# A change to a kernel

A Trainium2 kernel in raw Bass. Each change is traced through the code before it is run; then its result is given, and at the end why.

## The inputs

From the reference program:

~~~python
D_MODEL = 2048
BATCH = 1
SEQ = 256
DEPTH = 1
DEC_BATCH = 1
DEC_SEQ = 32
PAST_LEN = 256
CHUNK = 64
Q_BLOCK = 128
ROPE_THETA = 500000.0
EPS = 1e-6
A_HEADS = 8
A_KV_HEADS = 2
A_HEAD_DIM = 128
A_ROT = A_HEAD_DIM // 4
A_WIDTH = A_HEADS * A_HEAD_DIM
IDX_HEADS = 16
IDX_DIM = 64
IDX_ROT = IDX_DIM // 4
TOPK_MAX = 256
B_HEADS = 8
Q_LORA = 512
KV_LORA = 512
NOPE_DIM = 128
ROPE_DIM = 64
V_DIM = 128
B_WIDTH = B_HEADS * V_DIM
SPLIT_SIZES = (A_WIDTH, A_KV_HEADS * A_HEAD_DIM, A_KV_HEADS * A_HEAD_DIM, A_WIDTH,
               IDX_HEADS * IDX_DIM, IDX_DIM, IDX_HEADS,
               Q_LORA, KV_LORA, ROPE_DIM, B_WIDTH, 2 * D_MODEL)
PROJ_WIDTH = sum(SPLIT_SIZES)
kernel_name = 'dsa_mla_gated_hybrid_stream_step'
_drawn_inputs = setup_inputs
def setup_inputs(seed: int = 0) -> dict:
    key = jax.random.key(seed)
    ks = jax.random.split(key, 20)
    f32 = jnp.float32
    nrm = lambda k, shape, s: jax.random.normal(k, shape, f32) * s
    return {
        'x_prompt': nrm(ks[0], (BATCH, SEQ, D_MODEL), 1.0),
        'x_sample': nrm(ks[1], (DEC_BATCH, DEC_SEQ, D_MODEL), 1.0),
        'cache_a_k': nrm(ks[2], (DEPTH, DEC_BATCH, PAST_LEN, A_KV_HEADS, A_HEAD_DIM), 1.0),
        'cache_a_v': nrm(ks[3], (DEPTH, DEC_BATCH, PAST_LEN, A_KV_HEADS, A_HEAD_DIM), 1.0),
        'cache_idx_k': nrm(ks[4], (DEPTH, DEC_BATCH, PAST_LEN, IDX_DIM), 1.0),
        'cache_mla_ckv': nrm(ks[5], (DEPTH, DEC_BATCH, PAST_LEN, KV_LORA), 1.0),
        'cache_mla_krope': nrm(ks[6], (DEPTH, DEC_BATCH, PAST_LEN, ROPE_DIM), 1.0),
        'norm_g': 1.0 + nrm(ks[7], (DEPTH, D_MODEL), 0.01),
        'w_in': nrm(ks[8], (DEPTH, D_MODEL, PROJ_WIDTH), D_MODEL ** -0.5),
        'w_uq': nrm(ks[9], (DEPTH, Q_LORA, B_HEADS, NOPE_DIM + ROPE_DIM), Q_LORA ** -0.5),
        'q_norm_g': 1.0 + nrm(ks[10], (DEPTH, Q_LORA), 0.01),
        'kv_norm_g': 1.0 + nrm(ks[11], (DEPTH, KV_LORA), 0.01),
        'w_uk': nrm(ks[12], (DEPTH, KV_LORA, B_HEADS, NOPE_DIM), KV_LORA ** -0.5),
        'w_uv': nrm(ks[13], (DEPTH, KV_LORA, B_HEADS, V_DIM), KV_LORA ** -0.5),
        'w_o_a': nrm(ks[14], (DEPTH, A_WIDTH, D_MODEL), A_WIDTH ** -0.5),
        'w_o_b': nrm(ks[15], (DEPTH, B_WIDTH, D_MODEL), B_WIDTH ** -0.5),
        'w_out': nrm(ks[16], (DEPTH, D_MODEL, D_MODEL), D_MODEL ** -0.5),
        'final_g': 1.0 + nrm(ks[17], (D_MODEL,), 0.01),
    }
def setup_inputs(seed=0):
    import zlib
    import numpy as np
    out = dict(_drawn_inputs(seed))
    spreads = {}
    factors = {'cache_mla_krope': 3.687,
     'norm_g': 5.558,
     'q_norm_g': 8.0,
     'kv_norm_g': 5.511,
     'final_g': 5.651}
    for name, (base, spread) in spreads.items():
        noise = np.random.default_rng([zlib.crc32(name.encode()), seed]).standard_normal(out[name].shape)
        drawn = base * np.exp(spread * noise) if base else spread * noise
        out[name] = __import__('jax').numpy.asarray(drawn.astype(out[name].dtype))
    for name, factor in factors.items():
        out[name] = (out[name] * factor).astype(out[name].dtype)
    return out
~~~

## The kernel

This version passes the check below. Parts that the changes do not touch are left out, as marked.

~~~python
from contextlib import ExitStack
import numpy as np
import concourse.bass as bass
from concourse import mybir
F32 = mybir.dt.float32
F32R = mybir.dt.float32r
ALU = mybir.AluOpType
ACT = mybir.ActivationFunctionType
AX_X = mybir.AxisListType.X
P = 128
D_MODEL = 2048
SEQ, DEC, PAST = 256, 32, 256
NTOK = DEC + SEQ
NKEY = PAST + NTOK
# ... lines 15 to 21 left out
LORA = 512
KD = D_MODEL // P
KL = LORA // P
KH = KD // 2
# ... lines 26 to 29 left out
A_SCALE = A_DIM ** -0.5
B_SCALE = (NOPE + ROPE) ** -0.5
COL_AQ, COL_AK, COL_AV, COL_AGATE, COL_IQ, COL_IK, COL_IW, COL_CQ, COL_CKV, COL_KR, COL_BGATE, COL_MG, PROJ = (
    0, 1024, 1280, 1536, 2560, 3584, 3648, 3664, 4176, 4688, 4752, 5776, 9872)
TOK = [(SEQ, DEC), (0, P), (P, P)]
NEW = PAST
PROMPT = PAST + DEC
ORDERED = [(PAST + DEC, 0, SEQ), (PAST, SEQ, DEC)]
ASKED = slice(CHUNK, NTOK)
QUARTER = KD // 4
PARTS = [(0, 2), (2, 2), (4, 2), (6, 2), (8, 4), (12, 4)]
WARM = 10
# ... lines 42 to 47 stand in the diff
STEP_FILL_A = 2 * G_FILL_A
STEP_UQ = 2 * G_FILL_B
STEP_UKT = STEP_UQ + 4
STEP_UK = STEP_UKT + 2
STEP_UV = STEP_UK + 2
STEP_FILL_B = STEP_UV + 2
LATE = STEP_FILL_B - STEP_UQ
STEP_UVR = STEP_FILL_B + 8
STEP_MG = STEP_UVR + 2
STEP_GATE = STEP_MG + 16
STEP_Y = STEP_GATE + 16
STEP_OUT = STEP_Y + 16
# ... lines 60 to 62 left out
def pieces_done(q):
    return 5 if q in (2 * STEP_UK, 2 * STEP_MG) else 1
# ... lines 65 to 68 left out
def piece_cols(q):
    if STEP_UQ <= q // 2 < STEP_UKT:
        return slice(768 * (q % 2), 768 * (q % 2) + 768)
    return slice(1024 * (q % 2), 1024 * (q % 2) + 1024)
def small_cols(k, n):
    first = 1024 * (k % KH // QUARTER) + P * (k % QUARTER)
    return slice(first, first + P * n)
# ... lines 76 to 78 left out
class Tally:
    def __init__(self, sem):
        self.sem, self.n, self.it, self.per = sem, 0, None, 0
    def add(self, ins):
        ins.then_inc(self.sem, 1)
# ... lines 84 to 88 left out
        self.it, self.per, self.start = it, per, self.n
    def leave(self, turns):
        assert self.n - self.start == self.per, (self.n - self.start, self.per)
# ... lines 92 to 102 left out
def filling(turn, units, filled):
    left = FILLING - filled
    return range(filled + turn * left // (units + 1), filled + (turn + 1) * left // (units + 1)) if turn >= 0 else ()
# ... lines 106 to 109 left out
UK_BANKS = (0, 2, 3, 1)
# ... lines 111 to 117 left out
    run = len(IDX_UNITS) // 4
# ... lines 119 to 125 left out
def hybrid_layer(nc, d):
# ... lines 127 to 134 left out
    w_out = rows(d["w_out"], KD)
    ctx = ExitStack()
    with ctx:
        def sem(name):
            return ctx.enter_context(nc.semaphore(name))
        def at(name, shape, offset, dtype=F32):
            t = nc.alloc_sbuf_tensor_at(name, shape, dtype, offset=offset)
            end = offset + 4 * int(np.prod(shape[1:]))
            assert end <= nc.sbuf_usable_end, (name, end)
            return t, end
        def row(start, *parts):
            made = []
            for name, shape, *dtype in parts:
                t, start = at(name, shape, start, *dtype)
                start = -(-start // 32) * 32
                made.append(t)
            return (*made, start)
        (norm_g, x_hi, x_lo, small_t, raw, w_hi, w_lo, ident, ones, rope_tab, lora_g, small_u, x_rstd, o_base) = row(
            -(-nc.sbuf_base // 64) * 64,
            ("norm_g_sb", [P, KD]), ("x_hi", [P, KD, NTOK], F32R), ("x_lo", [P, KD, NTOK], F32R), ("small_t", [P, 16]),
            ("raw", [P, RAW, 2048]),
            ("w_hi", [P, 2, 2048], F32R), ("w_lo", [P, 2, 2048], F32R), ("ident_sb", [P, P]), ("ones", [P, P]),
            ("rope_sb", [P, 6, NTOK]), ("lora_g", [P, 2, KL]), ("small_u", [P, 12]),
            ("x_rstd", [P, 1, NTOK]))
        ss, var, root, rstd = (small_t[:, 4 * i:4 * i + 4] for i in range(4))
        mx, neg_mx, sum_p, inv_p = (small_u[:, 3 * i:3 * i + 3] for i in range(4))
        o_t, arena = at("o_t", [P, 16, NTOK], o_base)
        z_stage, z_shuf, z_cos, sq_z, lat_var, lat_r, _ = row(
# ... lines 163 to 168 stand in the diff
        kr_t, _ = at("kr_t", [P, 2, NKEY], arena)
        x_t, _ = at("x_t", [P, KD, NTOK], at_y)
        x_sq, x_ss, x_var, x_root, w_iw, w_iwg, d_end = row(at_x, ("x_sq", [P, KD, NTOK]), ("x_ss", [P, NTOK]), ("x_var", [P, NTOK]),
                                               ("x_root", [P, NTOK]), ("w_iw", [P, KD, IDX_HEADS]),
                                               ("w_iwg", [P, KD, 32]))
        assert d_end <= at_y
        probs_a, probs_ta, aq_t, ka_t, va_past, kv_tok, work, at_l = row(
            at_y, ("probs_a", [P, AHEAD + 2, PAST + DEC]), ("probs_ta", [P, 2, 3, P]),
            ("aq_t", [P, 8, NTOK]), ("ka_t", [P, A_KV, NKEY]), ("va_past", [P, 2, 256]), ("kv_tok", [P, 3, 512]),
            ("work", [P, 3, PAST + DEC]))
        cq_hi, cq_lo, ckv_tok, iw_tok, top8, iw_four, sel, _ = row(
            at_l, ("cq_hi", [P, KL, NTOK], F32R), ("cq_lo", [P, KL, NTOK], F32R), ("ckv_tok", [P, 3, LORA]),
            ("iw_tok", [P, 3, IDX_HEADS]), ("top8", [P, 2, 8]), ("iw_four", [P, 4]),
            ("sel", [P, IDX_HEADS]))
        ckv_past, score, s_end = row(at_y, ("ckv_past", [P, KL, PAST]), ("score", [P, 3, PAST + DEC]))
        relu_ring, _ = at("relu_ring", [P, 4, 512], at_l)
        iq_t, _ = at("iq_t", [P, 8, NTOK], at_f)
        lora_z, _ = at("lora_z", [P, 2, KL, NTOK], at_f)
        ik_t, ik_z, kr_swap, iw_q, _ = row(at_x, ("ik_t", [P, NKEY]), ("ik_z", [P, NTOK]), ("kr_swap", [P, NTOK]),
                                           ("iw_q", [P, NTOK]))
        ckv_hi, ckv_lo, _ = row(at_x, ("ckv_hi", [P, KL, NKEY], F32R), ("ckv_lo", [P, KL, NKEY], F32R))
        probs_b, probs_tb, p_end = row(at_x, ("probs_b", [P, AHEAD + 1, PAST + DEC]), ("probs_tb", [P, 2, 3, P]))
        assert p_end <= at_f - 32 * NTOK
# ... lines 192 to 194 left out
        vb, v_end = at("vb", [P, 2, 1024], at_v)
        qr_swap, at_q = at("qr_swap", [P, 4, NTOK], at_v)
        q_abs, q_end = at("q_abs", [P, 2, LORA], at_q)
        assert max(v_end, q_end) <= at_l
        qa_hi, qa_lo, o_abs, a_end = row(at_l, ("qa_hi", [P, 2, KL, P], F32R), ("qa_lo", [P, 2, KL, P], F32R),
                                         ("o_abs", [P, 2, P]))
        o_lat, _ = at("o_lat", [P, 2, KL, P], at_l)
        assert a_end <= at_l + 32 * NTOK
        ckv_old, _ = at("ckv_old", [P, 2, LORA], at_l + 32 * NTOK + 4 * LORA)
        merge_g, _ = at("merge_g", [P, 32, NTOK], at_f - 32 * NTOK)
# ... lines 205 to 208 left out
        h_tok, _ = at("h_tok", [P, 3, D_MODEL], at_f - 32 * NTOK)
        final_g, h_sum, h_sq, h_ss, _ = row(
            at_y + 64 * NTOK, ("final_g_sb", [P, D_MODEL]), ("h_sum", [P, 2, 3, 512]), ("h_sq", [P, 512]),
            ("h_ss", [P, 3, 5]))
        m_s, _ = at("m_s", [P, KD, DEC], arena)
        ps = ctx.enter_context(nc.psum_tensor("ps", [P, 8, 512], F32))
        small = ps[:, 4, 0:NTOK]
        def pair(n):
            return ps[:, 2 * (n % 2):2 * (n % 2) + 2, 0:NTOK]
        def tokens_of(group):
            return ASKED if G_IQ <= group < G_AK else slice(0, NTOK)
        def z_slot(group):
# ... lines 221 to 226 stand in the diff
        small_landed = [sem(f"small_landed{i}") for i in range(len(PARTS))]
        hi_begun, lo_begun = sem("hi_begun"), sem("lo_begun")
        halves_cleared = sem("halves_cleared")
        rope_landed, lora_g_landed = sem("rope_landed"), sem("lora_g_landed")
        consts_landed, past_landed, va_landed = sem("consts_landed"), sem("past_landed"), sem("va_landed")
        ckv_past_landed, res_landed, fg_landed = sem("ckv_past_landed"), sem("res_landed"), sem("fg_landed")
        xsq_done, xss_done, xsum_ready, xvar_done, xroot_done = (
            sem(n) for n in ("xsq_done", "xss_done", "xsum_ready", "xvar_done", "xroot_done"))
        xhi_done, xlo_done = sem("xhi_done"), sem("xlo_done")
        small_copied, roped, tr_ready, tr_copied = (sem(n) for n in ("small_copied", "roped", "tr_ready", "tr_copied"))
        idx_ready, relu_done, idx_added = sem("idx_ready"), sem("relu_done"), sem("idx_added")
        sq_done, sumsq_ready, lat_var_done, lat_root_done, lat_normed = (
            sem(n) for n in ("sq_done", "sumsq_ready", "lat_var_done", "lat_root_done", "lat_normed"))
        lat_hi, lat_lo, past_lat_hi, past_lat_lo, tok_ready, tok_copied = (
            sem(n) for n in ("lat_hi", "lat_lo", "past_lat_hi", "past_lat_lo", "tok_ready",
                             "tok_copied"))
        h_weighted, h_rstd, h_ready_act = sem("h_weighted"), sem("h_rstd"), sem("h_ready_act")
        h_ready_pool = sem("h_ready_pool")
        ones_set, h_cleared, gate_mixed = sem("ones_set"), sem("h_cleared"), sem("gate_mixed")
        scores_ready, scores_read, neg_ready, p_ready, pn_ready = (
            sem(n) for n in ("scores_ready", "scores_read", "neg_ready", "p_ready", "pn_ready"))
        pt_ready, pt_copied, o_ready, o_copied = (sem(n) for n in ("pt_ready", "pt_copied", "o_ready", "o_copied"))
        uq_ready, uq_copied, q_roped = sem("uq_ready"), sem("uq_copied"), sem("q_roped")
        qabs_ready, qabs_copied, qat_ready, qa_hi_done, qa_lo_done = (
            sem(n) for n in ("qabs_ready", "qabs_copied", "qat_ready", "qa_hi_done", "qa_lo_done"))
        ckv_old_landed, oabs_ready, oabs_copied, oabs_turned = (
            sem(n) for n in ("ckv_old_landed", "oabs_ready", "oabs_copied", "oabs_turned"))
        uk_ready, uk_copied, uv_ready, uv_copied = (sem(n) for n in ("uk_ready", "uk_copied", "uv_ready", "uv_copied"))
        gate_ready, gate_used, gated_hi_done, gated_lo_done = (
            sem(n) for n in ("gate_ready", "gate_used", "gated_hi_done", "gated_lo_done"))
        y_read, m_done, merge_done = sem("y_read"), sem("m_done"), sem("merge_done")
        raw_read, rows_ready, h_added, h_squared, h_ready = (
            sem(n) for n in ("raw_read", "rows_ready", "h_added", "h_squared", "h_ready"))
        h_var_done, h_root_done = sem("h_var_done"), sem("h_root_done")
        pads_cleared, probs_padded, sq_added = sem("pads_cleared"), sem("probs_padded"), sem("sq_added")
        quarters_moved, unasked_cleared = sem("quarters_moved"), sem("unasked_cleared")
        iw_landed, iw_cleared, iw_weighted, iw_ready, first_landed = (
            sem(n) for n in ("iw_landed", "iw_cleared", "iw_weighted", "iw_ready", "first_landed"))
        ident_landed, idx_out = sem("ident_landed"), sem("idx_out")
        cos_done, selected, masks_copied = sem("cos_done"), sem("selected"), sem("masks_copied")
        dve_self = sem("dve_self")
        kv_out, ckv_out, y_out = sem("kv_out"), sem("ckv_out"), sem("y_out")
# ... lines 269 to 274 stand in the diff
                dst = raw[:, k0 // KH, small_cols(k0, n)].rearrange("p (k n) -> p k n", k=n)
                sp.dma_start(dst, d["w_small"][:, k0:k0 + n, :]).then_inc(small_landed[i], 16)
                sp.dma_start(x_t[:, k0:k0 + n, :], d["x_t"][:, k0:k0 + n, :]).then_inc(x_landed[i], 16)
            def load(step, src, it=0, part=slice(0, 2048)):
                if step - RAW in DIRECT and isinstance(it, int):
# ... lines 280 to 287 stand in the diff
                with sp.Fori(0, turns) as it:
                    for j in range(4):
                        load(steps_of(group) + j, w_in[:, KH * (j % 2):KH * (j % 2) + KH,
                                                       bass.ds(it * 512 + (col + 256 * (j // 2)), 256)], it)
            for j in range(8):
                col = COL_IQ + 256 * (j // 2)
                if j < 2:
                    sp.wait_ge(x_landed[len(PARTS) - 3 + j], 16)
                if j == 0:
                    for p, done in enumerate((first_landed, raw_landed[2])):
                        dst = raw[:, 2, 1024 * p:1024 * p + 1024].rearrange("p (k n) -> p k n", k=PIECE)
                        sp.dma_start(dst, w_in[:, PIECE * p:PIECE * p + PIECE, col:col + 256]).then_inc(done, 16)
                    continue
                load(steps_of(G_IQ) + j, w_in[:, KH * (j % 2):KH * (j % 2) + KH, col:col + 256])
            for j in range(4):
                col = COL_AK + 256 * (j // 2)
                load(STEP_AK + j, w_in[:, KH * (j % 2):KH * (j % 2) + KH, col:col + 256])
# ... lines 305 to 307 left out
            for j in range(4):
                load(STEP_UQ + j, w_uq[:, :, 384 * j:384 * j + 384], part=slice(0, 4 * 384))
            for j in range(2):
                load(STEP_UKT + j, d["w_ukt"][:, 4 * j:4 * j + 4, :])
            for j in range(2):
                load(STEP_UK + j, w_uk[:, :, 512 * j:512 * j + 512])
            for j in range(2):
                load(STEP_UV + j, w_uv[:, :, 512 * j:512 * j + 512])
            load_w_in(G_FILL_B, 2, COL_MG + P * merge_tile(G_FILL_B))
            for j in range(2):
                load(STEP_UVR + j, w_uv[:, :, 512 * j:512 * j + 512])
            for j in range(4):
                col = COL_MG + P * merge_tile(G_MG) + 256 * (j // 2)
                load(STEP_MG + j, w_in[:, KH * (j % 2):KH * (j % 2) + KH, col:col + 256])
            load_w_in(G_MG + 2, 3, COL_MG + P * merge_tile(G_MG + 2))
            load_w_in(G_GATE, 2, COL_AGATE)
            load_w_in(G_GATE + 4, 2, COL_BGATE)
            with sp.Fori(0, 4) as it:
                for j in range(4):
# ... lines 327 to 333 stand in the diff
                (t0, n) = TOK[tt]
                if by_act:
                    sp.wait_ge(h_ready_act, count)
                elif count == 0:
                    sp.wait_ge(h_ready_pool, 1)
                else:
                    sp.wait_ge(h_ready, count)
                cols = slice(part * D_MODEL // parts, (part + 1) * D_MODEL // parts)
                dst = d["y_sample"] if tt == 0 else d["y_prompt"][t0:t0 + n, :]
                sp.dma_start(dst[:, cols], h_tok[0:n, tt, cols]).then_inc(y_out, 16)
            sp.wait_ge(y_out, 8 * 16)
        @block.gpsimd
        def _(pool):
# ... lines 347 to 424 left out
            pool.wait_ge(lat_normed, 2 * KL)
# ... lines 426 to 441 left out
        def _(pe):
            def three(out, hi, lo, x_h, x_l, first, last):
                nc.tensor.matmul(out, hi, x_h, start=first, stop=False)
                nc.tensor.matmul(out, hi, x_l, start=False, stop=False)
                return nc.tensor.matmul(out, lo, x_h, start=False, stop=last)
            def weights(step, k):
                cols = 1536 if STEP_UQ <= step < STEP_UKT else 2048
                return [w[:, step % 2, 0:cols].rearrange("p (k n) -> p k n", k=k) for w in (w_hi, w_lo)]
            def tile_part(step, group, half, m, ks, x_h, x_l):
                hi, lo = weights(step, KH)
                cols, t = slice(m * P, (m + 1) * P), tokens_of(group)
                for k in ks:
                    last = three(pair(group)[:, m, t], hi[:, k, cols], lo[:, k, cols], x_h[:, KH * half + k, t],
                                 x_l[:, KH * half + k, t], half == 0 and k == 0, half == 1 and k == KH - 1)
                return last
            def half_group(step, group, half, x_h, x_l, it=0, between=None):
                for p in range(2):
                    if p and between:
                        between()
                    pe.wait_ge(lo_done, 2 * (step + RAW * it) + p + 1)
                    ks = range(PIECE * p, PIECE * p + PIECE)
                    tile_part(step, group, half, 0, ks, x_h, x_l)
                    tile_part(step, group, half, 1, ks, x_h, x_l).then_inc(step_done, 1)
            def fill(first_group, part):
                for i in part:
# ... lines 467 to 472 left out
                    if i % KH == 0:
                        pe.wait_ge(lo_done, 2 * steps_of(group) + piece + 1)
                    last = tile_part(steps_of(group) + half, group, half, m, [PIECE * p + k], x_hi, x_lo)
                    if i % KH == KH - 1:
                        last.then_inc(step_done, 1)
# ... lines 478 to 499 left out
            for k in range(KD):
# ... lines 501 to 505 left out
                elif k in (2, QUARTER + 2, KH, KH + QUARTER):
                    pe.wait_ge(lo_done, k // QUARTER + 1)
                pe.wait_ge(xlo_done, k + 1)
                hi, lo = (w[:, half, small_cols(k, 1)] for w in (w_hi, w_lo))
                last = three(small, hi, lo, x_hi[:, k, :], x_lo[:, k, :], k == 0, k == KD - 1)
                if k % QUARTER == QUARTER - 1:
                    last.then_inc(step_done, 1)
# ... lines 513 to 527 left out
            for i in range(IDX_PIECES):
# ... lines 529 to 534 left out
                for u in units_after(i)[::2]:
# ... lines 536 to 539 left out
                    for j, h in enumerate(heads):
                        for odd in range(2):
                            rows64 = slice(64 * odd, 64 * odd + 64)
# ... lines 543 to 568 left out
            pe.wait_ge(lat_normed, 2 * KL)
            pe.wait_ge(past_lat_lo, 2)
            for k in range(KL):
                last = nc.tensor.transpose(ps[0:DEC, 4, k * P:(k + 1) * P], lora_z[:, 1, k, SEQ:NTOK], ident[:])
            last.then_inc(tok_ready, 1)
            def scores(u):
# ... lines 575 to 578 left out
                if branch == "B" and kind == 0:
                    for k in range(KL):
                        three(ps[:, bank, 0:nk], qa_hi[:, h, k, :], qa_lo[:, h, k, :], ckv_hi[:, k, 0:nk], ckv_lo[:, k, 0:nk],
# ... lines 582 to 603 left out
            def values(u):
# ... lines 605 to 612 left out
                if branch == "B" and kind == 0:
                    for k in range(KL):
                        cols = slice(k * P, (k + 1) * P)
# ... lines 616 to 649 left out
            for j in range(4):
                step = STEP_UQ + j
                pe.wait_ge(lo_done, 2 * step + 2)
                hi, lo = weights(step, KL)
                for i in range(3):
# ... lines 655 to 659 left out
                    for k in range(KL):
                        cols = slice(i * P, (i + 1) * P)
                        last = three(ps[:, (n + 2) % 4, 0:NTOK], hi[:, k, cols], lo[:, k, cols], cq_hi[:, k, :], cq_lo[:, k, :], k == 0, k == KL - 1)
                    last.then_inc(uq_ready, 1)
            pe.wait_ge(uq_copied, 11)
            for j in range(2):
                step = STEP_UKT + j
                pe.wait_ge(raw_landed[step % RAW], landed(step))
                turned = raw[:, step % RAW, :].rearrange("p (h n) -> p h n", h=4)
# ... lines 669 to 672 left out
            def turn_q_abs():
                pe.wait_ge(qabs_copied, 2)
                for j in range(2):
                    for k in range(KL):
                        last = nc.tensor.transpose(ps[:, 6 + j, k * P:(k + 1) * P], q_abs[:, j, k * P:(k + 1) * P], ident[:])
                    last.then_inc(qat_ready, 1)
            prompt = slice(PROMPT, PROMPT + SEQ)
            for h in range(B_HEADS):
                step = STEP_UK + h // 4
                if h % 4 == 0:
                    pe.wait_ge(lo_done, 2 * step + 2)
                if h == 3:
                    pe.wait_ge(uq_copied, 12)
                elif h >= 4:
                    pe.wait_ge(uk_copied, h - 3)
                hi, lo = weights(step, KL)
                cols = slice((h % 4) * P, (h % 4 + 1) * P)
                for k in range(KL):
                    last = three(ps[:, UK_BANKS[h % 4], 0:SEQ], hi[:, k, cols], lo[:, k, cols], ckv_hi[:, k, prompt],
                                 ckv_lo[:, k, prompt], k == 0, k == KL - 1)
                last.then_inc(uk_ready, 1)
                if h == 1:
                    turn_q_abs()
            for n in range(4):
                step, w = STEP_UV + n // 2, n % 2
                if w == 0:
                    pe.wait_ge(lo_done, 2 * step + 2)
# ... lines 700 to 710 stand in the diff
            pe.wait_ge(ckv_old_landed, 16)
            attention(N_A, len(UNITS), G_FILL_B, 0)
            for j in range(2):
                step = STEP_UVR + j
                pe.wait_ge(raw_landed[step % RAW], landed(step))
                raw_uv = raw[:, step % RAW, :].rearrange("p (k n) -> p k n", k=KL)
                for k in range(KL):
                    for i in range(4):
                        last = nc.tensor.matmul(ps[DEC * i:DEC * i + DEC, 4 + j, 0:P], o_lat[:, j, k, DEC * i:DEC * i + DEC],
                                                raw_uv[:, k, P * i:P * i + P], start=k == 0, stop=k == KL - 1)
                        if k == i == 0:
                            last.then_inc(step_done, 2)
# ... lines 723 to 729 left out
            def branch_out(step, group, b, it=0):
                if isinstance(it, int) and group == 0:
# ... lines 732 to 734 left out
                hi, lo = weights(step, KH)
                for p in range(2):
                    pe.wait_ge(lo_done, 2 * (step + RAW * it) + p + 1)
                    for m in range(2):
                        for k in range(PIECE * p, PIECE * p + PIECE):
                            cols = slice(m * P, (m + 1) * P)
                            last = three(ps[:, 2 - 2 * b + m, 0:NTOK], hi[:, k, cols], lo[:, k, cols],
                                         og_hi[:, 8 * b + k, :], og_lo[:, 8 * b + k, :], k == 0, k == KH - 1)
                    last.then_inc(step_done, 1)
# ... lines 744 to 750 left out
            def half_rows_out(b, s, p, tt, cols, bank, first, clears=True):
                step, (t0, n) = STEP_OUT + 4 * b + s, TOK[tt]
                hi, lo = (w[:, :, cols] for w in weights(step, 4))
                out = ps[:, bank, first:first + 256]
                for i in (2 * p, 2 * p + 1):
                    k = 4 * s + i
                    nc.tensor.matmul(out, m_hi[:, k, t0:t0 + n], hi[:, i, :], start=clears and k == 0, stop=False,
                                     skip_group_check=True)
                    nc.tensor.matmul(out, m_hi[:, k, t0:t0 + n], lo[:, i, :], start=False, stop=False,
                                     skip_group_check=True)
                    last = nc.tensor.matmul(out, m_lo[:, k, t0:t0 + n], hi[:, i, :], start=False, stop=k == KD - 1,
                                            skip_group_check=True)
                return last
            def rows_out(b, s, p, tt):
# ... lines 765 to 775 stand in the diff
                last.then_inc(raw_read, 1)
            for b in range(4):
                if b >= 2:
                    pe.wait_ge(h_added, 3 * (b - 1))
# ... lines 780 to 787 stand in the diff
                        if s == 3 and p == 1:
                            last.then_inc(rows_ready, 1)
                        if b == 3:
                            half_rows_out(b, s, p, 2, *LAST_HALVES[0], 0)
                            last = half_rows_out(b, s, p, 2, *LAST_HALVES[1], 0)
# ... lines 793 to 799 stand in the diff
                        pe.wait_ge(lo_done, 2 * (STEP_OUT + 12 + s) + p + 1)
                        last = rows_out(3, s, p, 1) if part is None else half_rows_out(3, s, p, 2, *part, 0)
                last.then_inc(rows_ready, 1)
        @block.scalar
        def _(act):
            def piece_hi(q, it=0):
# ... lines 806 to 815 stand in the diff
            def to_stage(group):
                act.wait_ge(step_done, 2 * steps_of(group) + 4)
                if group == G_SMALL:
                    nc.scalar.copy(z_stage[:, 0, 0, :], small)
                    nc.scalar.copy(z_stage[0:ROPE, 0, 1, :], small[ROPE:2 * ROPE, :]).then_inc(pair_read, 1)
                    return
                if group == G_AQ:
                    act.wait_ge(pair_read, G_AQ)
                if group >= G_AQ:
                    act.wait_ge(stage_used, max(rotated_before(group) - 1, G_AK + 1))
                elif group >= G_IQ + 3:
                    act.wait_ge(stage_used, group - 3)
                t = tokens_of(group)
                nc.scalar.copy(z_slot(group)[:, :, t], pair(group)[:, :, t]).then_inc(pair_read, 1)
# ... lines 830 to 833 left out
            for i, (k0, n) in enumerate(PARTS):
                cols = small_cols(k0, n)
                act.wait_ge(small_landed[i], 16)
                nc.scalar.copy(w_hi[:, k0 // KH, cols], raw[:, k0 // KH, cols])\
                    .then_inc(hi_begun if i in (0, 2) else hi_done, 1)
# ... lines 839 to 844 left out
            for half in range(2):
                split_hi(2 + half)
                ks = slice(KH * half, KH * half + KH)
                nc.scalar.activation(x_sq[:, ks, :], x_t[:, ks, :], ACT.Square).then_inc(xsq_done, 1)
            to_stage(G_SMALL)
            for g in range(G_IQ, G_AK):
                for p in range(4):
# ... lines 852 to 857 left out
                    if g == G_IQ + 1 and p == 1:
                        for a, b in ((0, 32), (32, 0)):
                            nc.scalar.copy(kr_swap[a:a + 32, :], z_stage[b:b + 32, 0, 1, :]).then_inc(small_copied, 1)
# ... lines 861 to 881 left out
            for g in range(G_CQ, G_AQ):
# ... lines 883 to 885 left out
                if g == G_CQ + 1:
                    act.wait_ge(idx_added, len(IDX_UNITS))
                    for c in range(1, 4):
                        nc.scalar.copy(relu_ring[0:DEC, c, 0:PAST + DEC], score[DEC * c:DEC * c + DEC, 0, :])                            .then_inc(quarters_moved, 1)
                b = (g - G_CQ) // 2
                if g == G_CQ + 1:
                    for tt, (_, n) in enumerate(TOK):
                        act.wait_ge(tr_ready, 2 + tt)
                        nc.scalar.copy(kv_tok[0:n, tt, 256:512], ps[0:n, 4 + tt, 0:256]).then_inc(tr_copied, 1)
                if g == G_CQ + 2:
# ... lines 896 to 898 left out
                    for c in range(2):
                        cols = slice(2 * c, 2 * c + 2)
                        nc.scalar.copy(ckv_hi[:, cols, 0:PAST], ckv_past[:, cols, :]).then_inc(past_lat_hi, 1)
# ... lines 902 to 906 left out
            for g in range(G_AQ, G_FILL_A):
                split_hi(2 * g + 2)
                if g == G_FILL_A - 1:
                    act.wait_ge(lat_normed, 2 * KL)
                    nc.scalar.copy(cq_hi[:], lora_z[:, 0, :, :]).then_inc(lat_hi, 1)
                    for to, t0, n in ORDERED:
                        last = nc.scalar.copy(ckv_hi[:, :, to:to + n], lora_z[:, 1, :, t0:t0 + n])
# ... lines 914 to 922 left out
            nc.scalar.copy(ckv_tok[0:DEC, 0, :], ps[0:DEC, 4, :]).then_inc(tok_copied, 1)
# ... lines 924 to 936 left out
            def copy_turned(u):
# ... lines 938 to 943 left out
                last = nc.scalar.copy(probs_t[:, u % 2, 0:full, :],
                                      ps[:, 6, 0:full * P].rearrange("p (j q) -> p j q", j=full))
                if full < len(tiles):
                    nk = tiles[full][1]
                    last = nc.scalar.copy(probs_t[0:nk, u % 2, full, :], ps[0:nk, 6, full * P:(full + 1) * P])
# ... lines 949 to 962 left out
            def attention(first, end, group, filled):
                def part(turn):
                    return filling(turn, end - first, filled)
# ... lines 966 to 973 left out
                for turn in range(end - first - 1, end - first + 1):
                    next_hi(group, part(turn))
                for turn in range(end - first - 3, end - first + 1):
                    tanh_of(group, part(turn))
# ... lines 978 to 981 left out
            for j in range(4):
                for i in range(2):
                    n = 3 * j + i
                    act.wait_ge(uq_ready, n + 1)
                    nc.scalar.copy(qn_t[:, 2 * j + i, :], ps[:, (n + 2) % 4, 0:NTOK]).then_inc(uq_copied, 1)
                bank = (3 * j + 4) % 4
                act.wait_ge(uq_ready, 3 * j + 3)
                nc.scalar.sem_inc(step_done, 2)
# ... lines 990 to 993 left out
                nc.scalar.copy(qr_z[:, j, :], ps[:, bank, 0:NTOK])
                for a, b in ((0, 32), (32, 0), (64, 96), (96, 64)):
                    last = nc.scalar.copy(qr_swap[a:a + 32, j, :], ps[b:b + 32, bank, 0:NTOK])
                last.then_inc(uq_copied, 1)
            split_hi(STEP_UK + 1)
            for h in range(B_HEADS):
                act.wait_ge(uk_ready, h + 1)
                nc.scalar.copy(kb_t[:, h, :], ps[:, UK_BANKS[h % 4], 0:SEQ]).then_inc(uk_copied, 1)
                if h == 1:
                    for j in range(2):
                        act.wait_ge(qat_ready, j + 1)
                        nc.scalar.copy(qa_hi[:, j, :, :], ps[:, 6 + j, :].rearrange("p (k q) -> p k q", k=KL))\
                            .then_inc(qa_hi_done, 1)
                if h % 4 == 3:
                    nc.scalar.sem_inc(step_done, 6 if h == 3 else 2)
                    split_hi(STEP_UV + h // 4)
            for half in range(2):
                act.wait_ge(uv_ready, 2 * half + 2)
                nc.scalar.sem_inc(step_done, 2)
# ... lines 1013 to 1025 left out
            def gate_tanh(group, it=0):
                act.wait_ge(pair_read, group + 1 + 2 * it)
                if not (isinstance(it, int) and group < G_GATE + 2):
# ... lines 1029 to 1031 left out
            def gated_hi(group, it=0):
                act.wait_ge(gate_used, group - G_GATE + 1 + 2 * it)
                nc.scalar.copy(og_hi[:, bass.ds(it * 4 + 2 * (group - G_GATE), 2), :], gate_x[:, group % 2, :, :])\
# ... lines 1035 to 1068 left out
            def normalise_out(tt, part, parts):
                n, cols = TOK[tt][1], slice(part * D_MODEL // parts, (part + 1) * D_MODEL // parts)
                nc.scalar.activation(h_tok[0:n, tt, cols], h_tok[0:n, tt, cols], ACT.Copy,
                                     scale=rstd[0:n, tt:tt + 1]).then_inc(h_ready_act, 1)
            for half in range(2):
                split_hi(STEP_OUT + half)
            nc.scalar.activation(root[:, 3:4], ones[:, 0:1], ACT.Sqrt)
            for n in range(2, 16):
                split_hi(STEP_OUT + n)
# ... lines 1078 to 1082 left out
            root_of(slice(0, 2), 1)
            normalise_out(1, 0, 2)
            normalise_out(0, 0, 2)
            for half in range(2):
                act.wait_ge(h_added, 12 + half)
                act.wait_ge(h_squared, 11 + half)
                cols = slice(256 * half, 256 * half + 256)
                nc.scalar.activation(h_sq[:, cols], h_sum[:, 1, 2, cols], ACT.Square,
                                     accum_out=h_ss[:, 2, 3 + half:4 + half]).then_inc(h_squared, 1)
            root_of(slice(2, 3), 2)
            for part in (1, 3):
                normalise_out(2, part, 4)
        @block.vector
        def _(dve):
            own = Tally(dve_self)
            def settled(ins):
                dve.wait_ge(dve_self, own.add(ins))
# ... lines 1100 to 1106 stand in the diff
                for p in range(2):
                    piece_lo(2 * step + p, it)
            def refine(r, v, t):
                settled(nc.vector.tensor_tensor(t, r, r, ALU.mult))
                settled(nc.vector.tensor_tensor(t, t, v, ALU.mult))
                settled(nc.vector.tensor_scalar(t, t, -0.5, 1.5, ALU.mult, ALU.add))
                settled(nc.vector.tensor_tensor(r, r, t, ALU.mult))
            dve.wait_ge(consts_landed, 16)
            for i, (k0, n) in enumerate(PARTS):
                half, cols = k0 // KH, small_cols(k0, n)
                if i in (0, 2):
                    dve.wait_ge(hi_begun, i // 2 + 1)
                else:
                    dve.wait_ge(hi_done, k0 // QUARTER + 1)
                nc.vector.tensor_tensor(w_lo[:, half, cols], raw[:, half, cols], w_hi[:, half, cols].bitcast(F32),
                                        ALU.subtract).then_inc(lo_begun if i in (0, 2) else lo_done, 1)
# ... lines 1123 to 1127 left out
            def halve(first, n):
                a, b = slice(first, first + n), slice(first + n, first + 2 * n)
# ... lines 1130 to 1158 left out
            def table(i, like, t=slice(0, NTOK)):
                return rope_tab[:, i:i + 1, t].broadcast_to(like)
            def scaled(dst, src, group, it=0):
                dve.wait_ge(step_done, 2 * (steps_of(group) + 2 + RAW * it))
                if isinstance(it, int) and group in (G_AV, G_FILL_A):
# ... lines 1164 to 1207 left out
            for i in range(IDX_PIECES):
# ... lines 1209 to 1211 left out
                if i == 4:
                    rotate(G_AK, [(ka_t[:, :, to:to + n], slice(t0, t0 + n)) for to, t0, n in ORDERED], 0, SWAP_16)
# ... lines 1214 to 1266 left out
            for i in range(2, STEP_FILL_A - STEP_CQ):
# ... lines 1268 to 1279 left out
                if g >= G_AQ and half == 1:
                    rotate(g, [(aq_t[:, 2 * (g - G_AQ):2 * (g - G_AQ) + 2, :], slice(0, NTOK))], 0, SWAP_16)
                if g == G_CQ + 3 and half == 0:
                    for b in range(2):
                        dve.wait_ge(past_lat_hi, b + 1)
                        cols = slice(2 * b, 2 * b + 2)
                        nc.vector.tensor_tensor(ckv_lo[:, cols, 0:PAST], ckv_past[:, cols, :], ckv_hi[:, cols, 0:PAST].bitcast(F32), ALU.subtract).then_inc(past_lat_lo, 1)
# ... lines 1287 to 1289 left out
                if g == G_AQ + 2:
# ... lines 1291 to 1293 left out
                    for k in range(KL):
# ... lines 1295 to 1297 left out
            dve.wait_ge(lat_normed, 2 * KL)
# ... lines 1299 to 1303 left out
            def ckv_low():
                dve.wait_ge(lat_hi, 2)
                for to, t0, n in ORDERED:
                    last = nc.vector.tensor_tensor(ckv_lo[:, :, to:to + n], lora_z[:, 1, :, t0:t0 + n],
                                                   ckv_hi[:, :, to:to + n].bitcast(F32), ALU.subtract)
# ... lines 1309 to 1336 left out
            def copy_out(u):
# ... lines 1338 to 1342 left out
                if branch == "B" and kind == 0:
                    ins = nc.vector.tensor_copy(o_lat[:, h, :, :], ps[:, 7, :].rearrange("p (k q) -> p k q", k=KL))
                elif kind == 0:
# ... lines 1346 to 1359 left out
            def attention(first, end, group, filled, begun, late):
# ... lines 1361 to 1374 left out
                for turn in range(end - first - 2, end - first + 1):
                    if turn == end - first:
                        copy_out(end - 1)
                    after(group, filling(turn, end - first, filled))
# ... lines 1379 to 1387 left out
            for j in range(2):
                dve.wait_ge(qa_hi_done, j + 1)
                nc.vector.tensor_tensor(qa_lo[:, j, :, :], ps[:, 6 + j, :].rearrange("p (k q) -> p k q", k=KL),
# ... lines 1391 to 1399 left out
            for n in range(4):
                dve.wait_ge(uv_ready, n + 1)
                nc.vector.tensor_copy(vb[:, n % 2, 512 * (n // 2):512 * (n // 2) + 512], ps[:, UK_BANKS[n], :])\
# ... lines 1403 to 1457 left out
            def merge_a(j, it=0):
                dve.wait_ge(step_done, 2 * (STEP_Y + 2 * j + 1 + RAW * it))
# ... lines 1460 to 1462 left out
            def merge_b(j, it=0):
                dve.wait_ge(step_done, 2 * (STEP_Y + 2 * j + 2 + RAW * it))
# ... lines 1465 to 1482 left out
                for j in range(2, 4):
                    split_lo(STEP_Y + 2 * j, it)
                    merge_b(j - 1, it)
                    split_lo(STEP_Y + 2 * j + 1, it)
                    merge_a(j, it)
            own.leave(3)
            split_lo(STEP_OUT)
            merge_b(7)
            split_lo(STEP_OUT + 1)
            def add_rows(b, tt):
                cols, n, bank = slice(512 * b, 512 * b + 512), TOK[tt][1], OUT_BANKS[b % 2][tt]
                h = h_sum[0:n, b % 2, tt, :]
# ... lines 1495 to 1501 stand in the diff
                            in1=h if i else h_tok[0:n, 0, cols], op0=ALU.mult, op1=ALU.add)
                        if i < 3:
                            settled(last)
                else:
                    if tt == 1:
                        dve.wait_ge(rows_ready, b + 1)
                    else:
                        dve.wait_ge(step_done, 2 * (STEP_OUT + 4 * b + 4))
                    last = nc.vector.scalar_tensor_tensor(out=h, in0=ps[:, bank, :], scalar=0.25, in1=h_tok[:, tt, cols],
                                                          op0=ALU.mult, op1=ALU.add)
                last.then_inc(h_added, 1)
                dve.wait_ge(h_added, 3 * b + tt + 1)
# ... lines 1514 to 1524 left out
            def normalise_out(tt, part, parts):
                n, cols = TOK[tt][1], slice(part * D_MODEL // parts, (part + 1) * D_MODEL // parts)
# ... lines 1527 to 1529 left out
            for n in range(2, 16):
                split_lo(STEP_OUT + n)
# ... lines 1532 to 1539 left out
            rstd_of(slice(0, 2), 11, 1)
            normalise_out(1, 1, 2)
            dve.wait_ge(h_squared, 9)
            for half in range(2):
                cols = slice(1536 + 256 * half, 1792 + 256 * half)
# ... lines 1545 to 1582 left out
OUTPUTS = [("y_prompt", (SEQ, D_MODEL)), ("y_sample", (DEC, D_MODEL)), ("new_a_v_prompt", (SEQ, 256)),
           ("new_a_v_sample", (DEC, 256)), ("new_a_k", (P, A_KV, NTOK)), ("new_idx_k", (IDX_DIM, NTOK)),
           ("new_ckv", (P, KL, NTOK)), ("new_krope", (ROPE, NTOK))]
SHAPES = {"new_a_k": (A_KV, A_DIM), "new_a_v": (A_KV, A_DIM), "new_idx_k": (IDX_DIM,), "new_ckv": (LORA,),
          "new_krope": (ROPE,)}
def kernel(**inputs):
    import concourse.bacc as bacc
    from concourse.bass_utils import run_bass_kernel_spmd
    flat = {
# ... lines 1592 to 1595 left out
        "w_o_b": (1024, D_MODEL), "w_out": (D_MODEL, D_MODEL), "final_g": (D_MODEL,)}
# ... lines 1597 to 1614 left out
    arrays["in_ckv_t"] = np.ascontiguousarray(arrays["in_cache_mla_ckv"].T.reshape(KL, P, PAST).transpose(1, 0, 2))
# ... lines 1616 to 1636 left out
~~~

## The check

Each version is built for the chip and then run in the instruction-level simulator with its race detector on. The run must end, and the outputs must be finite and agree with the reference within bounds. A version can fail by a data race, a semaphore race, a deadlock, NaN or inf, wrong values, a read of memory that it has not written, or a refusal by the build. The simulator fills memory that was never written with NaN and refuses most reads of bytes that still belong to an earlier tile.

## Change 1, to the kernel above

~~~diff
--- before.py
+++ after.py
@@ -42,6 +42,7 @@
 OUT_BANKS = ((4, 5, 6), (0, 1, 7))
 LAST_HALVES = ((slice(0, 256), 7), (slice(256, 512), 2))
 RAW = 4
+RAW_OUT = 6
 G_SMALL, G_IQ, G_AK, G_AV, G_CQ, G_AQ, G_FILL_A, G_FILL_B, G_MG, G_GATE, G_END = 0, 1, 5, 6, 7, 11, 15, 19, 23, 31, 39
 STEP_AK = 2 * G_AK
 STEP_CQ = 2 * G_CQ
@@ -163,6 +164,8 @@
             o_base, ("z_stage", [P, 2, 2, NTOK]), ("z_shuf", [P, 2, NTOK]), ("z_cos", [P, 2, NTOK]),
             ("sq_z", [P, KL, NTOK]), ("lat_var", [P, 2, NTOK]), ("lat_r", [P, 2, NTOK]))
         og_lo, _ = at("og_lo", [P, 16, NTOK], o_base, F32R)
+        raw_more, more_end = at("raw_more", [P, RAW_OUT - RAW, 2048], o_base)
+        assert more_end <= arena
         at_x = arena + 8 * NKEY
         at_f = at_x + 32 * NKEY
         at_y = at_f + 32 * NTOK
@@ -221,6 +224,7 @@
             slot = group % 4 if group < G_AK else group % 2
             return z_stage[:, slot, :, :] if slot < 2 else sq_z[:, 2 * slot - 4:2 * slot - 2, :]
         raw_landed = [sem(f"raw_landed{i}") for i in range(RAW)]
+        more_landed = [sem(f"more_landed{i}") for i in range(RAW_OUT - RAW)]
         hi_done, lo_done, step_done = sem("hi_done"), sem("lo_done"), sem("step_done")
         pair_read, stage_used = sem("pair_read"), sem("stage_used")
         x_landed = [sem(f"x_landed{i}") for i in range(len(PARTS))]
@@ -269,6 +273,16 @@
         block = ctx.enter_context(nc.Block())
         def landed(step, it=0):
             return 16 * (step // RAW + 1) - (16 if step % RAW < 2 else 0) + 16 * it
+        def slot_of(step):
+            return (STEP_OUT + (step - STEP_OUT) % RAW_OUT if step >= STEP_OUT else step) % RAW
+        def raw_of(step):
+            place = (step - STEP_OUT) % RAW_OUT if step >= STEP_OUT else 0
+            return raw_more[:, place - RAW, :] if place >= RAW else raw[:, slot_of(step), :]
+        def landing(step):
+            turn, place = divmod(step - STEP_OUT, RAW_OUT)
+            if place >= RAW:
+                return more_landed[place - RAW], 16 * (turn + 1)
+            return raw_landed[slot_of(step)], landed(STEP_OUT + place, turn)
         @block.sync
         def _(sp):
             for i, (k0, n) in enumerate(PARTS):
@@ -280,8 +294,6 @@
                     sp.wait_ge(qabs_ready if step < STEP_FILL_B else oabs_ready, step % 2 + 1)
                 elif step >= RAW:
                     sp.wait_ge(lo_done, 2 * (step - RAW + 1 + RAW * it))
-                if step >= STEP_OUT + RAW:
-                    sp.wait_ge(raw_read, (step - RAW - STEP_OUT) // 2 + 1)
                 dst = raw[:, step % RAW, part].rearrange("p (k n) -> p k n", k=src.shape[1])
                 sp.dma_start(dst, src).then_inc(raw_landed[step % RAW], 16)
             def load_w_in(group, turns, col):
@@ -327,7 +339,16 @@
                     w = (w_oa, w_ob)[j % 2]
                     load(STEP_Y + j, w[:, :, bass.ds(it * 512 + 256 * (j // 2), 256)], it)
             for n in range(16):
-                load(STEP_OUT + n, w_out[:, 4 * (n % 4):4 * (n % 4) + 4, 512 * (n // 4):512 * (n // 4) + 512])
+                if n < RAW:
+                    sp.wait_ge(lo_done, 2 * (STEP_OUT + n - RAW + 1))
+                elif n < RAW_OUT:
+                    sp.wait_ge(step_done, 2 * STEP_OUT)
+                else:
+                    sp.wait_ge(lo_done, 2 * (STEP_OUT + n - RAW_OUT + 1))
+                    sp.wait_ge(raw_read, (n - RAW_OUT) // 4 + 1)
+                sp.dma_start(raw_of(STEP_OUT + n).rearrange("p (k n) -> p k n", k=4),
+                             w_out[:, 4 * (n % 4):4 * (n % 4) + 4, 512 * (n // 4):512 * (n // 4) + 512])\
+                    .then_inc(landing(STEP_OUT + n)[0], 16)
             for tt, part, parts, by_act, count in ((1, 0, 2, True, 1), (1, 1, 2, False, 1), (0, 0, 2, True, 2),
                                                    (2, 0, 4, False, 2), (2, 1, 4, True, 3),
                                                    (2, 2, 4, False, 3), (2, 3, 4, True, 4), (0, 1, 2, False, 0)):
@@ -700,11 +721,15 @@
                 pe.wait_ge(uk_copied, 5 + n)
                 hi, lo = weights(step, KL)
                 keys = slice(PROMPT + P * w, PROMPT + P * w + P)
-                out = ps[:, UK_BANKS[n], :]
-                for k in range(KL):
-                    nc.tensor.matmul(out, ckv_hi[:, k, keys], hi[:, k, :], start=k == 0, stop=False)
-                    nc.tensor.matmul(out, ckv_hi[:, k, keys], lo[:, k, :], start=False, stop=False)
-                    last = nc.tensor.matmul(out, ckv_lo[:, k, keys], hi[:, k, :], start=False, stop=k == KL - 1)
+                for cols in (slice(0, 256), slice(256, 512)):
+                    out = ps[:, UK_BANKS[n], cols]
+                    for k in range(KL):
+                        nc.tensor.matmul(out, ckv_hi[:, k, keys], hi[:, k, cols], start=k == 0 and cols.start == 0,
+                                         stop=False, skip_group_check=True)
+                        nc.tensor.matmul(out, ckv_hi[:, k, keys], lo[:, k, cols], start=False, stop=False,
+                                         skip_group_check=True)
+                        last = nc.tensor.matmul(out, ckv_lo[:, k, keys], hi[:, k, cols], start=False, stop=k == KL - 1,
+                                                skip_group_check=True)
                 last.then_inc(uv_ready, 1)
             pe.wait_ge(q_roped, 1)
             pe.wait_ge(qa_lo_done, 2)
@@ -765,11 +790,11 @@
                 bank = OUT_BANKS[b % 2][tt]
                 half_rows_out(b, s, p, tt, slice(0, 256), bank, 0)
                 return half_rows_out(b, s, p, tt, slice(256, 512), bank, 256, clears=False)
-            def sample_out(b, steps):
-                for s in steps:
+            def sample_out(b):
+                for s in range(4):
                     step = STEP_OUT + 4 * b + s
-                    pe.wait_ge(raw_landed[step % RAW], landed(step))
-                    w = raw[:, step % RAW, :].rearrange("p (k n) -> p k n", k=4)
+                    pe.wait_ge(*landing(step))
+                    w = raw_of(step).rearrange("p (k n) -> p k n", k=4)
                     for i in range(4):
                         last = nc.tensor.matmul(ps[DEC * i:DEC * i + DEC, OUT_BANKS[b % 2][0], :], m_s[:, 4 * s + i, :],
                                                 w[:, i, :], start=s == 0, stop=s == 3)
@@ -780,8 +805,8 @@
                 for s in range(2 if b == 3 else 4):
                     if b == 0:
                         pe.wait_ge(m_done, 2 * s + 2)
-                    if s % 2:
-                        sample_out(b, (s - 1, s))
+                    if s == 3:
+                        sample_out(b)
                     for p in range(2):
                         pe.wait_ge(lo_done, 2 * (STEP_OUT + 4 * b + s) + p + 1)
                         last = rows_out(b, s, p, 1)
@@ -793,7 +818,7 @@
                         else:
                             last = rows_out(b, s, p, 2)
                         last.then_inc(step_done, 1)
-            sample_out(3, (2, 3))
+            sample_out(3)
             for part in (None, *LAST_HALVES):
                 for s in (2, 3):
                     for p in range(2):
@@ -806,10 +831,12 @@
                 step, cols = q // 2, piece_cols(q)
                 if isinstance(it, int) and q == 4:
                     act.wait_ge(first_landed, 16)
+                elif step >= STEP_OUT:
+                    act.wait_ge(*landing(step))
                 else:
                     act.wait_ge(raw_landed[step % RAW], landed(step, it))
                 act.wait_ge(step_done, freed_by(q) + 2 * RAW * it)
-                nc.scalar.copy(w_hi[:, step % 2, cols], raw[:, step % RAW, cols]).then_inc(hi_done, pieces_done(q))
+                nc.scalar.copy(w_hi[:, step % 2, cols], raw_of(step)[:, cols]).then_inc(hi_done, pieces_done(q))
             def split_hi(step, it=0):
                 for p in range(2):
                     piece_hi(2 * step + p, it)
@@ -1100,7 +1127,7 @@
             def piece_lo(q, it=0):
                 step, cols = q // 2, piece_cols(q)
                 dve.wait_ge(hi_done, q + 1 + 2 * RAW * it)
-                nc.vector.tensor_tensor(w_lo[:, step % 2, cols], raw[:, step % RAW, cols],
+                nc.vector.tensor_tensor(w_lo[:, step % 2, cols], raw_of(step)[:, cols],
                                         w_hi[:, step % 2, cols].bitcast(F32), ALU.subtract)\
                     .then_inc(lo_done, pieces_done(q))
             def split_lo(step, it=0):
@@ -1495,7 +1522,7 @@
                 if b >= 2:
                     dve.wait_ge(h_squared, 3 * (b - 2) + tt + 1)
                 if tt == 0:
-                    dve.wait_ge(raw_read, 2 * b + 2)
+                    dve.wait_ge(raw_read, b + 1)
                     for i in range(4):
                         last = nc.vector.scalar_tensor_tensor(
                             out=h, in0=ps[DEC * i:DEC * i + DEC, bank, :], scalar=0.25,
~~~

### Trace

**Step 1. Hunks in order.**
1. `RAW_OUT = 6`, a constant.
2. `raw_more`, [P,2,2048] F32 at `o_base`, sharing bytes with `o_t`, `og_lo` and the z-tiles.
3. Two semaphores, `more_landed`.
4. `slot_of`, `raw_of`, `landing`: place and landing count for steps from STEP_OUT on.
5. `load` loses its `raw_read` wait.
6. The `w_out` loads get their own waits and six places.
7. The UV matmul is cut into two 256-column halves, with start only on the first.
8. `sample_out(b)` covers four steps, called at s == 3, and after the loop for b = 3. `raw_read` goes up once per b.
9. `piece_hi` and `piece_lo` read `raw_of(step)`; ACT waits on `landing`.
10. `add_rows` waits for `raw_read` at b + 1.

**Step 2. Constants.** STEP_UQ = 38, STEP_UKT = 42, STEP_UK = 44, STEP_UV = 46, STEP_FILL_B = 48, STEP_UVR = 56, STEP_MG = 58, STEP_GATE = 74, STEP_Y = 90, STEP_OUT = 106. 106 % 4 = 2, so w_out pieces n = 0..3 go to raw slots 2, 3, 0, 1, as before. Piece n has place n % 6; places 4 and 5 are `raw_more[0]` and `raw_more[1]`.

**Step 3. Does `raw_more` fit?** It takes 2·2048·4 = 16384 bytes per partition. `o_t` and `og_lo` take 16·288·4 = 18432 from the same base, and `arena` is the end of `o_t`. The assertion `more_end <= arena` holds. `m_s` starts at `arena` and is untouched. The SBUF total does not grow.

**Step 4. Who still uses those bytes when n = 4 lands?** The last known tenant is `og_lo`, read by `branch_out` as `og_lo[:, 8 * b + k, :]` on every step of STEP_Y. The load waits with `sp.wait_ge(step_done, 2 * STEP_OUT)`, which is 212. `branch_out` increments twice per step, each on the last matmul of its p; the sixteen steps 90..105 carry the count from 180 to 212. Could ACT's `sem_inc(step_done, ...)` make 212 arrive early? Those belong to steps before 90 and are part of the 180, and `rows_out` increments only after the last `branch_out`. So 212 needs the last `branch_out` increment. That increment is on the matmul itself, and the Trainium skill's TensorE page says matmuls complete in program order, so every `og_lo` read is over. Writers of `og_lo`, and readers of `o_t` before it, precede those matmuls, and `raw_more` lies wholly inside the range that `og_lo` replaced. The placement of `m_hi` and `m_lo` is left out. They are filled by merges while `og_lo` is still wholly needed by later column tiles, so the passing program could not put them there.

**Step 5. Landing counts.** n = 0: `landed(106, 0)` = 16·27 = 432 on slot 2, the former value. n = 2: step 108, slot 0, 16·28 − 16 = 432. n = 6: turn 1, place 0, slot 2, 448. n = 9: place 3, step 109, slot 1, 432 + 16 = 448. n = 12: 464. Each slot takes one DMA per turn, so these agree. n = 4 and 5: `more_landed` at 16; n = 10 and 11: 32. The load increments `landing(STEP_OUT + n)[0]`, the same semaphore that is waited on.

**Step 6. Is a place overwritten too early?** A place has three readers: ACT in `piece_hi`, DVE in `piece_lo`, PE in `sample_out`. For n ≥ 6, `lo_done` at 2·(106 + n − 5) covers DVE for piece n − 6, and through `hi_done` ACT. `raw_read` at (n − 6)//4 + 1 covers PE: n = 6 and n = 9 replace pieces 0 and 3, both b = 0, and wait for 1; n = 10 replaces piece 4, b = 1, and waits for 2; n = 13 replaces 7, also 2; n = 14 and 15 replace 8 and 9, b = 2, and wait for 3. `last.then_inc(raw_read, 1)` sits after the s loop, once per call, on the final matmul. Both engines that wait on a landing count have passed it before the next DMA increments the same semaphore, so the semaphores do not race either.

**Step 7. Can the longer `sample_out` hang?** At b = 0, s = 3 it needs pieces 0..3, whose loads wait only on earlier work. It then raises `raw_read` to 1, which frees n = 6..9. At b = 1 it needs 4..7: 4 and 5 wait on 212 only, 6 and 7 on `raw_read` 1. At b = 2 it needs 8..11: 10 and 11 wait for 2, given at b = 1. At b = 3 the call follows the loop and needs 12..15: 14 and 15 wait for 3, given at b = 2. Compared with the old `(step - RAW - STEP_OUT) // 2 + 1`, n = 6 waits for the same point in PE's stream (after b = 0's pieces 2, 3), as do 10 and 14; n = 8, 9, 12 and 13 wait for an earlier point. No cycle appears for ACT or DVE, whose interleaving (partly left out) only sees loads permitted as early or earlier. The one new upstream condition, 212 for n = 4, comes from PE work that needs no w_out piece.

**Step 8. The sample bank.** `sample_out(b)` writes bank 4 (b even) or 0 (b odd), all four quadrants, start at s == 0 for each quadrant's own group. `rows_out` uses 5 and 6, or 1 and 7; the b = 3 halves use 7 and 2. No other group starts in the sample bank during the call. Bank 4 reuse at b = 2 follows `h_added` ≥ 3 and bank 0 at b = 3 follows ≥ 6, the complete reads of two blocks back. At b = 1, bank 0's old merge reads are over, since PE has passed `m_done` 8. `m_s` is read later than before, behind the same waits. DVE's `raw_read` at b + 1 reaches 4 for b = 3, the value after the final call. A `raw_read` wait in an unseen line cannot be checked; the printed waits are consistent.

**Step 9. The UV halves.** Half one, k = 0 has start true: the skill's PSUM page says this clears the bits of the whole 2 KiB bank over the written quadrants, here all four. Half two, columns 256..511, has start false at k = 0: bits are clear, so it overwrites; the later eleven matmuls add. The start is not repeated, and half one has had all its matmuls before half two begins, so half one is not disturbed. `hi[:, k, cols]` is [P,256], output [P,256]. `uv_ready` is raised on the last matmul of half two, and `uk_copied` at 5 + n frees the bank as before. Question: are stale bits possible in half two? Only if something set them after half one's clear; half one sets its own columns only.

**Step 10. Operands.** `raw_of(step)[:, cols]` slices a [P,2048] view; for steps below 106 it gives place 0 and `step % RAW`, unchanged. Steps in the loops are Python integers and stay below 106. `w_hi` still rotates on `step % 2`, with `freed_by` unaltered. DVE's two inputs both begin at partition 0. The DMA target is [P,4,512] F32, matching the source.

**Step 11. Weighing.** No fault was met. The riskiest new access is the DMA of n = 4 into `raw_more` over `og_lo`; `sp.wait_ge(step_done, 2 * STEP_OUT)` closes it. Remaining doubt lies in unseen lines that might wait on `raw_read`. The forecast is that the version passes.

Verdict before the run: it passes the check (chance of passing: 90 in 100).

### Result

The version passed the check. It also gave the right result on a Trainium2 chip.

## Why change 1 passed

A near version failed with a data race:

~~~text
RaceCondition: Single-core race (core 0)
WRITE(raw_53) without proper synchronization with prior op WRITE(raw_53) that updates raw_landed0 to 416, but this WRITE only waited on raw_landed0 >= 400. Both are SDMA packets (numbered per (queue, engine) ring, over the whole run, in the order their producers registered them): prior is packets on HWDGE queue of SP (qSPDynamicHW) engines 0,1,2,3,4,5,6,7,8,9,10,11,12,13,14,15 (#115 on engine 0); current is packets on HWDGE queue of SP (qSPDynamicHW) engines 0,1,2,3,4,5,6,7,8,9,10,11,12,13,14,15 (#117 on engine 0): same ring (engine 0), but no packet from #115 up to (not including) #117 carrie [cut]
[cut]
~~~

From that version to this one:

~~~diff
--- before.py
+++ after.py
@@ -274,12 +274,14 @@
         def landed(step, it=0):
             return 16 * (step // RAW + 1) - (16 if step % RAW < 2 else 0) + 16 * it
+        def slot_of(step):
+            return (STEP_OUT + (step - STEP_OUT) % RAW_OUT if step >= STEP_OUT else step) % RAW
         def raw_of(step):
-            slot = (step - STEP_OUT) % RAW_OUT if isinstance(step, int) and step >= STEP_OUT else step % RAW
-            return raw[:, slot, :] if slot < RAW else raw_more[:, slot - RAW, :]
+            place = (step - STEP_OUT) % RAW_OUT if step >= STEP_OUT else 0
+            return raw_more[:, place - RAW, :] if place >= RAW else raw[:, slot_of(step), :]
         def landing(step):
-            turn, slot = divmod(step - STEP_OUT, RAW_OUT) if step >= STEP_OUT else (0, step % RAW)
-            if slot >= RAW:
-                return more_landed[slot - RAW], 16 * (turn + 1)
-            return raw_landed[slot], landed(STEP_OUT + slot if step >= STEP_OUT else step, turn)
+            turn, place = divmod(step - STEP_OUT, RAW_OUT)
+            if place >= RAW:
+                return more_landed[place - RAW], 16 * (turn + 1)
+            return raw_landed[slot_of(step)], landed(STEP_OUT + place, turn)
         @block.sync
         def _(sp):
~~~

The easiest place to break is the hand-over of the four `raw` slots to `w_out`. STEP_OUT is 106 and 106 % 4 is 2, so the last STEP_Y loads, steps 102 to 105, sit in slots 2, 3, 0, 1. Piece n waits for `lo_done` at `2 * (STEP_OUT + n - RAW + 1)`. For n = 0 that is 206, which means step 102 has been split. The wait protects only the slot of step 102, slot 2. `slot_of` returns `(STEP_OUT + ...) % RAW`, so piece 0 goes there, and pieces 1 to 3 follow into 3, 0, 1.

The near version took `(step - STEP_OUT) % RAW_OUT` as the slot itself, so piece 0 went to slot 0, which step 104 had just been told to fill. `landed(104)` is 16·27 − 16 = 416 and `landed(100)` is 400: the message's two values. The pair is thus likely the loads of step 104 and piece 0, though the message prints no step. Piece 1 onto step 105 had the same gap.

The rule is in the message and the Trainium skill's DMA page: two DMAs on one ring that write the same bytes are not ordered by the ring; the later needs a wait from which the earlier's completion follows.

The new bytes hold too: `sp.wait_ge(step_done, 2 * STEP_OUT)` is 212, reached only by the last `branch_out` matmul.

The trace in hindsight. The forecast was right. Step 2 decided the place where the near version broke: slots 2, 3, 0, 1 for n = 0..3. It said "as before" without matching `lo_done` 206, 208, 210, 212 to steps 102 to 105; the match holds. Step 11 ranked the `og_lo` overlay as riskiest, while the near run failed on the slot mapping. Steps 4 and 8 rest partly on left-out lines: the place of `m_hi` and `m_lo`, and what `m_done` 8 covers. The pass settles, for the simulator, the doubt about an unseen `raw_read` wait; the separate chip run gave the right result.

To carry over. When a ring of buffers changes depth partway through a kernel, compute for each first load of the new ring which step last filled that slot, and check that the wait names that step; a ring index restarted at 0 need not match the old `step % RAW`.
